# A change to a kernel

A Trainium2 kernel in raw Bass. Each change is traced through the code before it is run; then its result is given, and at the end why.

## The inputs

From the reference program:

~~~python
D_MODEL = 1024
BATCH = 1
SEQ = 512
DEPTH = 2
N_META = 16
POOL_WIDTH = D_MODEL // 2
POOL_WINDOWS = (2, 4, 8, 16)
POOL_GROUPS = len(POOL_WINDOWS)
POOL_GROUP_DIM = POOL_WIDTH // POOL_GROUPS
N_HEADS = 8
QK_NOPE_DIM = 64
QK_ROPE_DIM = 32
QK_HEAD_DIM = QK_NOPE_DIM + QK_ROPE_DIM
V_HEAD_DIM = 64
MLA_WIDTH = N_HEADS * V_HEAD_DIM
KV_LORA_RANK = 256
Q_LORA_RANK = 768
ROPE_THETA = 10000.0
NORM_EPS = 1e-6
Q_BLOCK = 128
MASK_VALUE = -1e30
IN_SPLITS = (POOL_WIDTH, POOL_WIDTH, Q_LORA_RANK, KV_LORA_RANK, QK_ROPE_DIM, MLA_WIDTH, D_MODEL, D_MODEL)
D_IN = sum(IN_SPLITS)
IN_SPLIT_POINTS = tuple(int(v) for v in np.cumsum(IN_SPLITS)[:-1])
DEPTH_2 = 1
N_ATTN_HEADS = 8
SUB_HEAD_DIM = 64
V_HEAD_DIM_2 = 2 * SUB_HEAD_DIM
ATTN_WIDTH = N_ATTN_HEADS * V_HEAD_DIM_2
LAMBDA_BASE = 0.8
LAMBDA_AMP = 0.6
LAMBDA_RATE = 0.3
LRU_WIDTH = 1024
LRU_BLOCKS = 8
LRU_BLOCK_DIM = LRU_WIDTH // LRU_BLOCKS
CONV_WIDTH = 4
CONV_PAD_LEFT = (CONV_WIDTH - 1) // 2
LRU_C = 8.0
def setup_inputs(seed=0):
    out = dict(first_inputs(seed))
    for name, value in second_inputs(seed + 1).items():
        if name != "x":
            out[name + "_2"] = value
    return out
def setup_inputs(seed=0):
    import zlib
    import numpy as np
    out = dict(_drawn_inputs(seed))
    spreads = {}
    factors = {'norm_gain': 3.384,
     'pool_scale': 7.432,
     'q_a_norm_gain': 8.0,
     'kv_a_norm_gain': 8.0,
     'q_norm_gain': 8.0,
     'k_norm_gain': 8.0,
     'b_gates_2': 47.126,
     'q_norm_gain_2': 24.272,
     'k_norm_gain_2': 12.934,
     'attn_subln_gain_2': 109.695,
     'lru_ba_2': 200.0,
     'lru_bi_2': 200.0,
     'norm2_gain_2': 9.779,
     'b_group_router_2': 34.634,
     'b_expert_router_2': 44.8,
     'norm1_gain_2': 3.254,
     'lambda_q1_2': 6.163,
     'lambda_k1_2': 5.797,
     'lambda_k2_2': 5.626,
     'conv_w_2': 27.728,
     'conv_b_2': 64.0,
     'lru_wa_2': 45.512,
     'lru_wi_2': 43.408,
     'lru_lambda_2': 41.824,
     'w_lru_o_2': 8.0}
    for name, (base, spread) in spreads.items():
        noise = np.random.default_rng([zlib.crc32(name.encode()), seed]).standard_normal(out[name].shape)
        drawn = base * np.exp(spread * noise) if base else spread * noise
        out[name] = __import__('jax').numpy.asarray(drawn.astype(out[name].dtype))
    for name, factor in factors.items():
        out[name] = (out[name] * factor).astype(out[name].dtype)
    return out
~~~

## The kernel

This version passes the check below. Parts that the changes do not touch are left out, as marked.

~~~python
import math
from contextlib import ExitStack
import numpy as np
import concourse.bass as bass
from concourse import mybir
from concourse.alu_op_type import AluOpType as ALU
F32 = mybir.dt.float32
I32 = mybir.dt.int32
F32R = mybir.dt.float32r
U32 = mybir.dt.uint32
ACT = mybir.ActivationFunctionType
AX = mybir.AxisListType
P = 128
D = 1024
DC = D // P
SEQ = 512
META = 16
T = META + SEQ
# ... lines 19 to 22 left out
NOPE, ROPE, VD = 64, 32, 64
QK = NOPE + ROPE
QR, KVR = 768, 256
QC, KC = QR // P, KVR // P
POOLW = 512
PG = POOLW // P
# ... lines 29 to 32 left out
PAD = 16
LV = 22
C_U, C_Z, C_Q, C_ROPE, C_ZM, C_GP, C_GM = 0, 512, 1024, 2048, 2080, 2592, 3616
R_L, R_A, R_B, R_R, R_S, R_X, R_M, R_W, R_P, R_Q, R_WT, R_END = (
    0, 80, 400, 720, 800, 824, 904, 968, 1032, 1112, 1176, 1184)
R_V = 1200
R_KEY, R_TOP, R_SLOT = R_A, R_A + 128, R_A + 132
R_SEL, R_TO = (R_B, R_B + 64), (R_B + 128, R_B + 192)
SLOTS = 3
SLOT_F = 4096
LOW = 2 * SLOT_F
ACCS = 4
K_IDENT, K_MASK, K_ROT2, K_ROT1, K_FREQ, K_META, K_CNT = 0, 128, 256, 384, 416, 417, 433
K_BD = K_CNT + PG * PAD
K_TIE = K_BD + P
K_LT = K_TIE + 16
K_IOTA = K_LT + P
K_TOKEN = K_IOTA + P
K_FIRST = K_TOKEN + 4
K_ONES = K_FIRST + 16
OVER = 7
# ... lines 54 to 57 left out
S = SEQ
QT = S // P
# ... lines 60 to 65 left out
GROUPS, EPG = 4, 4
EXPERTS = GROUPS * EPG
HID = 512
# ... lines 69 to 109 left out
        self.slots = {}
        self.inside = None
        self.layer, self.before = None, {}
    def mark(self, sem, label=None, by=1):
        if self.layer == 0:
            self.before.setdefault(sem.name, self.value.get(sem.name, 0))
        self.value[sem.name] = self.value.get(sem.name, 0) + by
        if label is not None:
            assert (sem.name, label, self.layer) not in self.marks, label
            self.marks[sem.name, label, self.layer] = (self.inside and self.inside[0], self.value[sem.name])
# ... lines 120 to 138 left out
    def at(self, sem, label, back=0):
        if self.known is None:
            return 1
        marks = self.known.marks
        if self.layer is not None and back and self.layer == 0:
            return self.known.before[sem.name]
        if self.layer is not None and (sem.name, label, self.layer) in marks:
            return marks[sem.name, label, self.layer - back][1]
        key = (sem.name, label, None)
        loop, v = marks[key if key in marks else (sem.name, label, LAYERS - 1)]
        return self._value(sem.name, loop, v, back)
    def slot(self, label):
        if self.known is None:
            return 0
        slots = self.known.slots
        return next(slots[label, x] for x in (self.layer, None, LAYERS - 1) if (label, x) in slots)
# ... lines 155 to 158 left out
def program(nc, a, out, known=None, debug=None):
    n = Counts(known)
    mark, at, now = n.mark, n.at, n.now
    with ExitStack() as ctx:
# ... lines 163 to 174 left out
        upad, upad_split = sb_split("upad", [P, PG, PAD + T])
        zp, zp_split = sb_split("zp", [P, PG, T])
        latent, latent_split = sb_split("latent", [P, QC + KC, T])
# ... lines 178 to 181 left out
        gate = sb("gate", [P, 2, T])
        o, o_split = sb_split("o", [P, PG, T])
        trig, trig_split = sb_split("trig", [P, 2, T])
        const = sb("const", [P, K_TIE])
        ones = sb("ones", [P, P])
        vecs = sb("vecs", [P, LAYERS * LV])
        lv = sb("lv", [P, LV])
        small = sb("small", [P, 16])
# ... lines 190 to 197 left out
        logits = sb("logits", [P, QT, GROUPS + EXPERTS])
        rt = sb("rt", [P, 1, 8])
        rows_of = sb("rows_of", [P, EXPERTS + 1], U32)
# ... lines 201 to 204 left out
        def late(k, count):
            return rope_w[:, k - K_TIE:k - K_TIE + count]
# ... lines 207 to 210 left out
        flat = latent[:, :, :].rearrange("p c t -> p (c t)")
# ... lines 212 to 250 left out
        ident, mask = const[:, K_IDENT:K_IDENT + P], const[:, K_MASK:K_MASK + P]
        xr = hres[:, :, META:T]
        h2 = h[:, :, 0:S]
# ... lines 254 to 256 left out
        h2_up = [h_split[:, c, 0:S] for c in range(DC)]
        y_up = [latent_split[:, c, 0:S] for c in range(DC)]
        y_low = [zp_split[:, c, 0:S] if c < PG else o_split[:, c - PG, 0:S] for c in range(DC)]
# ... lines 260 to 266 stand in the diff
        v2 = workf[:, 0:QT * D].rearrange("p (j n) -> p j n", j=QT)
        merged = work[:, :, 0:S]
        lru_x = latent
# ... lines 270 to 280 left out
        PAIRS = 16
        x_tok = workf[:, 0:QT * D].rearrange("p (i d) -> p i d", i=QT)
# ... lines 283 to 290 stand in the diff
        kropef_split = krope_split[:, :, :].rearrange("p c t -> p (c t)")
        x_gath = [flat[:, i * D:(i + 1) * D] for i in range(2)]
        x_up = [flat_split[:, 2 * D:3 * D], vflat[:, 0:D]]
        x_low = [flat_split[:, 3 * D:4 * D], vflat[:, D:2 * D]]
# ... lines 295 to 299 left out
        RAW, UPS, HALF_W = 5, 6, SLOT_F // 2
        raw = [ring[:, i * SLOT_F:(i + 1) * SLOT_F] for i in (2, 0, 1)] + [hres[:, :, :].rearrange("p c t -> p (c t)")[:, 0:SLOT_F],
                                                                              qkf[:, 0:SLOT_F]]
# ... lines 303 to 312 stand in the diff
        act_evacuated = sem("act_evacuated")
        dve_evacuated = sem("dve_evacuated")
        act_made = sem("act_made")
        dve_made = sem("dve_made")
        pool_made = sem("pool_made")
# ... lines 318 to 334 left out
        y_zeroed = sem("y_zeroed")
        summed = sem("summed")
        raw_loaded = [sem(f"raw_loaded{i}") for i in range(RAW)]
        w_up_made = sem("w_up_made")
        w_low_made = sem("w_low_made")
        first_half = sem("first_half")
        x_in = [sem(f"x_in{i}") for i in range(2)]
# ... lines 342 to 388 left out
        def weight(name, of=ring):
# ... lines 390 to 392 left out
        def rope_weight(of):
            return of[:, :].rearrange("p (k m) -> p k m", k=DC)
# ... lines 395 to 401 stand in the diff
        place2 = dict(zip(GRANULES2, PLACE2))
        def spent_by(name):
# ... lines 404 to 411 left out
        def weight2(name, of=ring):
# ... lines 413 to 463 left out
        def weight_up(jobs_, i):
            _, name, _ = jobs_[i]
            places = places_up(jobs_)
# ... lines 467 to 487 left out
        def columns2(name, j, of=ring):
# ... lines 489 to 493 left out
        granules = [("gate", 0), ("up", 0)]
# ... lines 495 to 498 left out
        def granule_done(i):
            kind, e = granules[i]
            return {"gate": "g", "up": "eu", "down": "y"}[kind], e
        def granule_half(i, half, of):
            k, m = (DC, HID) if granules[i][0] != "down" else (HID // P, D)
            x = up_half[(2 * i + half) % UPS] if of == "up" else \
                (raw_low if of == "low" else raw)[i % RAW][:, half * HALF_W:(half + 1) * HALF_W]
            return x.rearrange("p (k m) -> p k m", m=m)
        def columns(name, j, of=ring):
# ... lines 508 to 512 left out
        def _(sp):
# ... lines 514 to 573 left out
            for n.layer in range(LAYERS):
                for i, (name, src) in enumerate(layer_granules(n.layer)):
                    if n.layer or i >= 4:
                        load_granule(i, name, src)
                    if n.layer == LAYERS - 1 and name == "gm2":
# ... lines 579 to 581 left out
                        for x, gains in enumerate(("q_norm_gain_2", "k_norm_gain_2")):
                            sp.dma_start(gain2[:, x, :], a[gains].to_broadcast([P, SUB])).then_inc(const_loaded, 16)
# ... lines 584 to 592 left out
            for name in GRANULES2:
# ... lines 594 to 596 left out
                else:
                    last = [x for x, place in zip(LAST1, PLACE1) if place == slot][-1]
                    sp.wait_ge(psum_filled, at(psum_filled, spent_in(last)))
# ... lines 600 to 620 left out
            for i, (kind, e) in enumerate(granules):
                slot = i % RAW
                if i == SLOTS:
                    for t in range(QT):
                        sp.wait_ge(act_evacuated, at(act_evacuated, ("h_tok", t)))
                        sp.dma_start(h_rows[t * P:(t + 1) * P, :], h_tok[:, t, :]).then_inc(h_stored, 16)
                if i >= RAW:
# ... lines 628 to 637 stand in the diff
                sp.dma_start(raw[slot].rearrange("p (k m) -> p k m", k=DC if kind != "down" else HID // P),
                             a[f"w_expert_{kind}_2"][0, e].rearrange("(k p) n -> p k n", p=P))\
                    .then_inc(raw_loaded[slot], 16)
            sp.wait_ge(psum_filled, at(psum_filled, ("y", EXPERTS - 1)))
# ... lines 642 to 648 left out
            for i in range(QT):
                sp.wait_ge(combined, i + 1)
                sp.dma_start(out[0, i * P:(i + 1) * P, :], x_tok[:, i, :]).then_inc(stored, 16)
            sp.wait_ge(stored, 16 * QT)
            if debug is not None:
                sp.wait_ge(dve_evacuated, at(dve_evacuated, ("out2", DC - 1)))
# ... lines 655 to 657 left out
        def _(pe):
            jobs = []
# ... lines 660 to 663 left out
            def accumulator(label, reader):
                slot = len(jobs) % ACCS
                if len(jobs) >= ACCS:
                    for x in jobs[-ACCS]:
                        released(*x)
                jobs.append([(label, reader, n.layer)])
                n.slots[label, n.layer] = slot
                return acc[:, slot, :, :]
            def done(ins, label):
                ins.then_inc(psum_filled, 1)
                mark(psum_filled, label)
# ... lines 675 to 677 left out
            def drained():
                last = {x[1].name: x for users in jobs[-ACCS:] for x in users}
# ... lines 680 to 685 left out
            def product(label, reader, lhs, rhs, rows_=P, at_row=0, before=None):
                dst = accumulator(label, reader)
                for k, w in enumerate(lhs):
                    if before:
                        before(k)
                    for half, x in enumerate(streamed(rhs(k), label)):
                        ins = nc.tensor.matmul(dst[at_row:at_row + rows_, half, 0:x.shape[1]], w, x,
                                               start=(k == 0), stop=(k == len(lhs) - 1),
                                               skip_group_check=True)
                done(ins, label)
            def product_split(label, reader, up, low, before=None):
# ... lines 697 to 702 left out
                last, rows_ = w1.shape[1] - 1, w1.shape[2]
                for k in range(last + 1):
                    if before:
                        before(k)
                    for half, (xu, xl) in enumerate(zip(streamed(up[k], label), streamed(low[k], label))):
                        for i, (w, x) in enumerate(((w1, xu), (w1, xl), (w0, xu))):
                            ins = nc.tensor.matmul(dst[0:rows_, half, 0:x.shape[1]], w[:, k, :], x,
                                                   start=(k == 0 and i == 0), stop=(k == last and i == 2),
                                                   skip_group_check=True)
# ... lines 712 to 1039 left out
            def lru(u):
# ... lines 1041 to 1044 left out
                if d == 0:
                    pe.wait_ge(pool_made, at(pool_made, ("conv", c)))
# ... lines 1047 to 1064 left out
            for x, m in gl_yl:
                if x == "gl":
                    product3(("gl", m), dve_evacuated, h2_up, h2_low)
                else:
                    product3(("yl", m), dve_evacuated, y_up, y_low,
# ... lines 1070 to 1083 stand in the diff
            for m in range(DC):
                product3(("out2", m), dve_evacuated, m2_up, m2_low,
# ... lines 1086 to 1129 stand in the diff
            def turn_tokens(label, source):
# ... lines 1131 to 1136 stand in the diff
                if e:
                    pe.wait_ge(act_evacuated, at(act_evacuated, ("xt", e - 1)))
                    pe.wait_ge(dve_evacuated, at(dve_evacuated, ("xt", e - 1)))
                turn_tokens(("xt", e), x_gath[e % 2])
            def three(dst, up, low, w_up_, w_low_, start, stop):
                for i, (x, w) in enumerate(((up, w_up_), (low, w_up_), (up, w_low_))):
                    ins = nc.tensor.matmul(dst, x, w, start=start and i == 0, stop=stop and i == 2,
                                           skip_group_check=True)
                return ins
            def into_hidden(kind, e):
                i = granule_no[kind, e]
                x = {"gate": "g", "up": "eu"}[kind]
# ... lines 1149 to 1154 stand in the diff
                        ins = three(BANK[x], xu[:, c, :], xl[:, c, :], wu[:, k, :], wl[:, k, :], c == 0, c == DC - 1)
                    if half == 0:
                        ins.then_inc(first_half, 1)
# ... lines 1158 to 1162 left out
            def out_of_hidden(e):
                i = granule_no["down", e]
                hu, hl = (t.rearrange("p (k s) -> p k s", k=HID // P) for t in (ht_up, ht_low))
                for half in range(2):
                    pe.wait_ge(w_low_made, 2 * i + half + 1)
# ... lines 1168 to 1174 left out
                    if half == 0:
                        ins.then_inc(first_half, 1)
# ... lines 1177 to 1192 left out
            def out_of_hidden_over():
                weights_of("down+")
                for half in range(2):
                    for k in range(HID // P):
                        ins = nc.tensor.matmul(TWO["y"][:, half, :], hid_t[:, k, :],
                                               weight("down+")[:, k, half * 512:(half + 1) * 512],
                                               start=(k == 0), stop=(k == HID // P - 1))
# ... lines 1200 to 1207 stand in the diff
            def hidden_of(e):
                pe.wait_ge(dve_evacuated, at(dve_evacuated, ("eu", e)))
                if e:
# ... lines 1211 to 1235 left out
            pe.wait_ge(act_evacuated, at(act_evacuated, ("y", EXPERTS - 1)))
            tiles = pe.value_load(over_i[0:1, 0:1], min_val=0, max_val=OVER)
            with pe.If(tiles > 0):
                with pe.Fori(0, tiles) as k:
                    n.enter("over", k, 1)
                    pe.wait_ge(dve_made, at(dve_made, ("pick", "+")))
                    pe.sem_inc(held, 1)
                    for i in range(QT):
                        ins = nc.tensor.matmul(BANK["pick"][:, 0:1], picks[0][:, i, :],
                                               late(K_TOKEN + i, 1), start=(i == 0), stop=(i == QT - 1))
# ... lines 1246 to 1248 left out
                    pe.wait_ge(act_evacuated, at(act_evacuated, ("xt", "+")))
# ... lines 1250 to 1258 left out
        def _(act):
# ... lines 1260 to 1268 left out
            nc.scalar.activation(cosT, krope[NOPE:QK, 1, :], ACT.Sin, scale=-1.0,
                                 bias=small[NOPE:QK, 0:1]).then_inc(act_made, 1)
# ... lines 1271 to 1538 left out
            def result2(label):
                act.wait_ge(psum_filled, at(psum_filled, label))
                return acc[:, n.slot((label)), 0, :]
            def evacuated(ins, label):
                ins.then_inc(act_evacuated, 1)
                mark(act_evacuated, label)
            def made(ins, label):
                ins.then_inc(act_made, 1)
                mark(act_made, label)
# ... lines 1548 to 1656 left out
            def lru_gates(u):
# ... lines 1658 to 1667 left out
                evacuated(nc.scalar.activation(tmp[1], acc[:, slot, 1, :], ACT.Tanh, scale=0.5,
                                               bias=half_bias[:, b:b + 1]), ("lru", u))
                act.wait_ge(dve_made, at(dve_made, ("lru_z", u)))
                if u >= 4:
                    act.wait_ge(dve_made, at(dve_made, ("lru_y", lru_units[u - 4][1])))
# ... lines 1673 to 1679 left out
            def lru_upper(c):
                act.wait_ge(dve_made, at(dve_made, ("lru_y", c)))
# ... lines 1682 to 1707 left out
            for x, m in gl_yl[1:]:
                if x == "gl":
                    gate2(("gl", m), DC + m, DC + m)
                    if m > 1:
                        weights2_upper(job_no2["gl", m] + 2)
# ... lines 1713 to 1736 stand in the diff
                                               ACT.Copy), label)
            def gated(tag):
# ... lines 1739 to 1741 left out
            def results(over, row):
# ... lines 1743 to 1745 left out
                          ("y", over))
                act.wait_ge(act_evacuated, at(act_evacuated, ("y", over)))
# ... lines 1748 to 1771 stand in the diff
                evacuated(nc.scalar.activation(x_up[e % 2], acc[:, 1, :, :].rearrange("p a b -> p (a b)"), ACT.Copy),
                          ("xt", e))
# ... lines 1774 to 1783 left out
            def expert_out(e):
                act.wait_ge(psum_filled, at(psum_filled, ("y", e)))
                if e:
                    act.wait_ge(y_main, 16 * e)
                evacuated(nc.scalar.activation(y_out, acc[:, 2, :, :].rearrange("p a b -> p (a b)"), ACT.Copy),
# ... lines 1789 to 1799 stand in the diff
                j = 2 * granule_no["gate", e + 1]
                weights_up(j + 2)
# ... lines 1802 to 1817 left out
            act.wait_ge(y_main, 16 * EXPERTS)
# ... lines 1819 to 1830 left out
        def _(dve):
# ... lines 1832 to 1836 left out
            def chain(ins):
                ins.then_inc(dve_step, 1)
                mark(dve_step)
                dve.wait_ge(dve_step, now(dve_step))
            def made(ins, label):
                ins.then_inc(dve_made, 1)
                mark(dve_made, label)
            def evacuated(ins, label):
                ins.then_inc(dve_evacuated, 1)
                mark(dve_evacuated, label)
# ... lines 1847 to 1914 left out
                evacuated(nc.vector.tensor_copy(sin_tok[:, :, half_:], src[:, 1, :, half_:]), "trig")
# ... lines 1916 to 2178 left out
            def result2(label):
                dve.wait_ge(psum_filled, at(psum_filled, label))
                return acc[:, n.slot((label)), 0, :]
# ... lines 2182 to 2358 left out
            for x, m in gl_yl[1:]:
# ... lines 2360 to 2363 left out
                weighed(("yl", m), ("gl", m), m, gate[:, m % 2, 0:S])
                dve.wait_ge(dve_evacuated, at(dve_evacuated, ("yl", m)))
# ... lines 2366 to 2391 stand in the diff
            evacuated(nc.vector.tensor_reduce(logits[:, :, :], src, AX.X, ALU.add), "logits_tok")
            dve.wait_ge(dve_evacuated, at(dve_evacuated, "logits_tok"))
# ... lines 2394 to 2409 left out
            chain(nc.vector.tensor_reduce(R[:, R_S:R_S + 20], four, AX.X, ALU.max))
            made(tt(r(R_X, 20, 4), four, spread(R[:, R_S:R_S + 20], 4), ALU.subtract), "shifted")
# ... lines 2412 to 2417 stand in the diff
            chain(nc.vector.reciprocal(R[:, R_S:R_S + 20], R[:, R_S:R_S + 20]))
# ... lines 2419 to 2451 stand in the diff
                evacuated(tt(x_low[e % 2], acc[:, 1, :, :].rearrange("p a b -> p (a b)"), x_up[e % 2].bitcast(F32),
                             ALU.subtract), ("xt", e))
# ... lines 2454 to 2457 left out
            def hidden_low(e):
                dve.wait_ge(act_evacuated, at(act_evacuated, ("ht", e)))
# ... lines 2460 to 2470 stand in the diff
                j = 2 * granule_no["gate", e + 1]
                weights_low(j + 2)
# ... lines 2473 to 2485 left out
            places = r(R_Q, QT, 16)
# ... lines 2487 to 2547 left out
                    made(nc.vector.tensor_copy(rows_of[:, 0:1], acc[:, 3, 1, 0:1]), ("rows_of", "+"))
# ... lines 2549 to 2562 left out
        def _(pool):
# ... lines 2564 to 2569 left out
            def chain(ins):
                ins.then_inc(pool_step, 1)
                mark(pool_step)
                pool.wait_ge(pool_step, now(pool_step))
# ... lines 2574 to 2597 left out
            for n.layer in range(LAYERS):
# ... lines 2599 to 2620 left out
                for g in range(PG):
# ... lines 2622 to 2640 left out
                    ins.then_inc(pool_made, 1)
# ... lines 2642 to 2650 left out
            def weights2_lower(i):
                label, name, j = JOBS_2[i]
                pool.wait_ge(act_made, at(act_made, ("wup",) + label))
                nc.gpsimd.tensor_tensor(columns2(name, j, ring_split), columns2(name, j), weight2_up(i).bitcast(F32),
                                        ALU.subtract).then_inc(pool_made, 1)
                mark(pool_made, ("wlow",) + label)
            for c in range(DC):
# ... lines 2658 to 2661 left out
                else:
                    pool.wait_ge(pool_made, at(pool_made, ("conv", c - 1)))
# ... lines 2664 to 2673 left out
                nc.gpsimd.tensor_tensor(lru_x[:, c, 0:S], y, z, ALU.add).then_inc(pool_made, 1)
                mark(pool_made, ("conv", c))
            for c in range(DC):
                pool.wait_ge(act_evacuated, at(act_evacuated, ("lg", c)))
                nc.gpsimd.tensor_tensor(gelu[c], gelu[c], inv2, ALU.mult).then_inc(pool_made, 1)
                mark(pool_made, ("lgs", c))
            pool.wait_ge(dve_made, at(dve_made, ("lru_y", DC - 1)))
            chain(nc.gpsimd.memset(padf[:, 0:D], 0.0))
# ... lines 2682 to 2689 stand in the diff
                nc.gpsimd.indirect_dma_start(x_gath[e % 2], None, h_rows,
                                             bass.IndirectOffsetOnAxis(rows_of[:, e:e + 1], 0)).then_inc(x_in[e % 2], 16)
            pool.wait_ge(dve_made, at(dve_made, "over"))
            tiles = pool.value_load(over_i[0:1, 0:1], min_val=0, max_val=OVER)
            with pool.If(tiles > 0):
                with pool.Fori(0, tiles) as k:
                    n.enter("over", k, 1)
                    pool.wait_ge(dve_made, at(dve_made, ("rows_of", "+")))
                    pool.sem_inc(held, 1)
                    nc.gpsimd.indirect_dma_start(x_gath[0], None, h_rows,
                                                 bass.IndirectOffsetOnAxis(rows_of[:, 0:1], 0)).then_inc(x_gathered, 16)
# ... lines 2701 to 2734 left out
~~~

## The check

Each version is built for the chip and then run in the instruction-level simulator with its race detector on. The run must end, and the outputs must be finite and agree with the reference within bounds. A version can fail by a data race, a semaphore race, a deadlock, NaN or inf, wrong values, a read of memory that it has not written, or a refusal by the build. The simulator fills memory that was never written with NaN and refuses most reads of bytes that still belong to an earlier tile.

## Change 1, to the kernel above

~~~diff
--- before.py
+++ after.py
@@ -260,7 +260,7 @@
         m2_up = [qk_split[:, c, 0:S] for c in range(DC)]
         m2_low = [work_split[:, c, 0:S] for c in range(DC)]
         logits_row = v[:, 0, :]
-        squared_tok = [flat[:, i * D:(i + 1) * D] for i in range(QT)]
+        squared2 = [latent[:, c, 0:S] for c in range(DC)]
         inv_tok = rt[:, 0, 0:QT]
         q2, k2 = qk[:, 0:DC, 0:S], qk[:, DC:, 0:S]
         workf = work[:, :, :].rearrange("p c t -> p (c t)")
@@ -283,8 +283,9 @@
         h_tok = qkf[:, 0:QT * D].rearrange("p (i d) -> p i d", i=QT)
         returned = qkf[:, 0:8 * D].rearrange("p (i d) -> p i d", i=8)
         zpf = zp[:, :, :].rearrange("p c t -> p (c t)")
-        picks = [trig[:, :, :].rearrange("p c t -> p (c t)")[:, i * 512:(i + 1) * 512]
-                 .rearrange("p (i s) -> p i s", i=QT) for i in range(2)]
+        picks, picks_whole = ([x[:, :, :].rearrange("p c t -> p (c t)")[:, i * 512:(i + 1) * 512]
+                               .rearrange("p (i s) -> p i s", i=QT) for i in range(2)] for x in (trig, trig_split))
+        R_whole = o_split[:, :, :].rearrange("p c t -> p (c t)")
         vtok = v[:, :, :].rearrange("p c t -> p (c t)")
         flat_split = latent_split[:, :, :].rearrange("p c t -> p (c t)")
         kropef = krope[:, :, :].rearrange("p c t -> p (c t)")
@@ -303,10 +304,11 @@
         raw_low = [ring_split[:, i * SLOT_F:(i + 1) * SLOT_F] for i in (2, 0, 1)] \
             + [x[:, :, :].rearrange("p c t -> p (c t)")[:, 0:SLOT_F] for x in (hres_split, qk_split)]
         h_halves, qk_halves = (x[:, :, :].rearrange("p c t -> p (c t)") for x in (h_split, qk_split))
-        up_half = [h_halves[:, 0:HALF_W], h_halves[:, HALF_W:2 * HALF_W],
-                   qk_halves[:, DC * T:DC * T + HALF_W], qk_halves[:, DC * T + HALF_W:DC * T + 2 * HALF_W],
+        up_half = [qk_halves[:, DC * T:DC * T + HALF_W], qk_halves[:, DC * T + HALF_W:DC * T + 2 * HALF_W],
                    zp_split[:, :, :].rearrange("p c t -> p (c t)")[:, 0:HALF_W],
-                   upad_split[:, :, :].rearrange("p c t -> p (c t)")[:, 0:HALF_W]]
+                   upad_split[:, :, :].rearrange("p c t -> p (c t)")[:, 0:HALF_W],
+                   h_halves[:, 0:HALF_W], h_halves[:, HALF_W:2 * HALF_W]]
+        EARLY_SPLITS = 4
         R = o[:, :, :].rearrange("p c t -> p (c t)")
         acc = ctx.enter_context(nc.psum_tensor("acc", [P, ACCS, 2, 512], F32))
         psum_filled = sem("psum_filled")
@@ -395,7 +397,7 @@
         GRANULES2 = ([f"{x}{i}" for x in ("q", "k", "v", "lx", "lg") for i in range(4)]
                      + ["lru0", "ga0", "ao0", "ga1", "ao1", "ga2", "lru1", "ao2", "ga3", "ao3", "gl0", "lo0", "gl1",
                         "lo1", "gl2", "lo2", "gl3", "lo3", "xo0", "xo1", "xo2", "xo3"])
-        PLACE2 = [0, 1, 2, 3] * 5 + [0, 1, 2, 3, 1, 2, 0, 3, 1, 2, 3, 0, 1, 2, 3, 0, 1, 2, 3, 0, 1, 2]
+        PLACE2 = [0, 1, 2, 3] * 5 + [0, 1, 2, 3, 1, 2, 0, 3, 1, 2, 3, 0, 1, 2, 0, 3, 1, 2, 0, 1, 3, 2]
         WIDE = 2 * P
         COLS2 = {f"{x}{i}": 1024 * j + WIDE * i
                  for j, x in enumerate(("q", "k", "v", "lx", "lg", "ga", "gl")) for i in range(4)}
@@ -628,10 +630,11 @@
                     label = granule_done(i - RAW)
                     sp.wait_ge(psum_filled, at(psum_filled, label))
                 elif slot < SLOTS:
-                    sp.wait_ge(psum_filled, at(psum_filled, (("gl", DC - 1), ("out2", 5), ("out2", DC - 1))[slot]))
+                    sp.wait_ge(psum_filled, at(psum_filled, (("gl", DC - 1), ("out2", 3), ("out2", DC - 1))[slot]))
                 elif slot == SLOTS:
                     sp.wait_ge(psum_filled, at(psum_filled, ("x_tok", QT - 1)))
                     sp.wait_ge(dve_made, at(dve_made, ("h3", DC - 1)))
+                    sp.wait_ge(x_in[0], 16)
                 else:
                     sp.wait_ge(h_stored, 16 * QT)
                     sp.wait_ge(x_in[0], 16)
@@ -1070,14 +1073,14 @@
                              before=(lambda k: pe.wait_ge(dve_made, at(dve_made, ("ylow", k)))) if m == 0 else None)
             def router_product(dst, k):
                 pe.wait_ge(dve_made, at(dve_made, ("h3", k)))
+                if k == DC - 1:
+                    pe.wait_ge(dve_evacuated, at(dve_evacuated, ("out2", DC - 1)))
                 r = SPAN * (k % 4)
                 return nc.tensor.matmul(dst[r:r + GROUPS + EXPERTS, 0, :], router[:, k, :], h2[:, k, :], start=(k < 4),
                                         stop=(k >= 4), skip_group_check=True)
             def x_turn(i):
-                dst = accumulator(("x_tok", i), dve_evacuated if i < QT - 1 else act_evacuated)
+                dst = accumulator(("x_tok", i), act_evacuated)
                 dst = dst.rearrange("p a b -> p (a b)")
-                if i == 0:
-                    pe.wait_ge(dve_evacuated, at(dve_evacuated, ("out2", DC - 1)))
                 for c in range(DC):
                     ins = nc.tensor.transpose(dst[:, c * P:(c + 1) * P], xr[:, c, i * P:(i + 1) * P], ident)
                 done(ins, ("x_tok", i))
@@ -1086,44 +1089,60 @@
                          before=(lambda k: pe.wait_ge(dve_made, at(dve_made, ("m2low", k)))) if m == 0 else None)
                 if m == DC - 3:
                     to_logits = accumulator("logits", dve_evacuated)
+                    jobs[-1].append(("ss_2", act_evacuated, n.layer))
+                    n.slots["ss_2", n.layer] = n.slots["logits", n.layer]
                     for k in range(4):
                         router_product(to_logits, k)
-            x_turn(0)
-            for k in range(4, DC):
-                ins = router_product(to_logits, k)
-            done(ins, "logits")
-            x_turn(1)
+            def norm_sums(of, begin):
+                for i in range(QT):
+                    ins = nc.tensor.matmul(to_logits[:, 1, i:i + 1], of[:, i * P:(i + 1) * P], ones[:, 0:1],
+                                           start=begin, stop=not begin, skip_group_check=True)
+                return ins
+            def h_turn(dst, i, chunks):
+                for c in chunks:
+                    ins = nc.tensor.transpose(dst[:, c * P:(c + 1) * P], h2[:, c, i * P:(i + 1) * P], ident)
+                return ins
+            def h_rows_turn(i):
+                dst = accumulator(("h_tok", i), act_evacuated).rearrange("p a b -> p (a b)")
+                done(h_turn(dst, i, range(DC)), ("h_tok", i))
+            for k in range(4, DC - 1):
+                router_product(to_logits, k)
+            first_rows = accumulator(("h_tok", 0), act_evacuated).rearrange("p a b -> p (a b)")
+            pe.wait_ge(pool_made, at(pool_made, "norm_sum"))
+            norm_sums(squared2[0], True)
+            h_turn(first_rows, 0, range(DC - 1))
+            done(router_product(to_logits, DC - 1), "logits")
+            pe.wait_ge(act_made, at(act_made, ("sq2", DC - 1)))
+            done(norm_sums(squared2[DC - 1], False), "ss_2")
+            done(h_turn(first_rows, 0, [DC - 1]), ("h_tok", 0))
+            jobs.append(jobs[-ACCS])
             dst = accumulator("logits_tok", dve_evacuated)
             pe.wait_ge(dve_evacuated, at(dve_evacuated, "logits"))
             for i in range(QT):
                 ins = nc.tensor.transpose(dst[:, 0, i * P:(i + 1) * P], logits_row[:, i * P:(i + 1) * P], ident)
             done(ins, "logits_tok")
-            x_turn(2)
-            x_turn(3)
-            for i in range(QT):
-                dst = accumulator(("h_tok", i), act_evacuated).rearrange("p a b -> p (a b)")
-                for c in range(DC):
-                    ins = nc.tensor.transpose(dst[:, c * P:(c + 1) * P], h2[:, c, i * P:(i + 1) * P], ident)
-                done(ins, ("h_tok", i))
+            for i in range(1, QT):
+                h_rows_turn(i)
+            x_turn(0)
+            dst = accumulator("places", dve_evacuated)
             pe.wait_ge(dve_made, at(dve_made, "chosen"))
-            dst = accumulator("places", dve_evacuated)
-            chosen = R[:, R_M:R_M + 64]
-            for i in range(QT):
-                for j in range(i + 1):
-                    lhs = late(K_LT, P) if j == i else ones[:, :]
-                    nc.tensor.matmul(dst[:, 0, 16 * i:16 * i + 16], lhs, chosen[:, 16 * j:16 * j + 16],
-                                     start=(j == 0), stop=(j == i))
-            for j in range(QT):
-                ins = nc.tensor.matmul(dst[:, 0, 64:80], ones[:, :], chosen[:, 16 * j:16 * j + 16],
-                                       start=(j == 0), stop=(j == QT - 1))
+            chosen = R[:, R_M:R_M + 80]
+            for shift in range(QT + 1):
+                ins = nc.tensor.matmul(dst[:, 0, 16 * shift:80], ones[:, :] if shift else late(K_LT, P),
+                                       chosen[:, 0:80 - 16 * shift], start=(shift == 0), stop=(shift == QT),
+                                       skip_group_check=True)
             done(ins, "places")
+            x_turn(1)
             dst = accumulator("rows_of", dve_evacuated)
             for j in range(2):
                 pe.wait_ge(dve_made, at(dve_made, ("pick", j)))
                 for i in range(QT):
-                    ins = nc.tensor.matmul(dst[:, 0, 0:EXPERTS], picks[j][:, i, :], R[:, R_TO[j] + 16 * i:R_TO[j] + 16 * i + 16],
+                    ins = nc.tensor.matmul(dst[:, 0, 0:EXPERTS], picks_whole[j][:, i, :],
+                                           R_whole[:, R_TO[j] + 16 * i:R_TO[j] + 16 * i + 16],
                                            start=(j == 0 and i == 0), stop=(j == 1 and i == QT - 1))
             done(ins, "rows_of")
+            x_turn(2)
+            x_turn(3)
             drained()
             BANK = {"g": acc[:, 0, 0, :], "eu": acc[:, 0, 1, :], "ht": acc[:, 3, 0, :], "pick": acc[:, 3, 1, :]}
             TWO = {"xt": acc[:, 1, :, :], "y": acc[:, 2, :, :]}
@@ -1131,6 +1150,8 @@
                 for c in range(DC):
                     ins = nc.tensor.transpose(TWO["xt"].rearrange("p a b -> p (a b)")[:, c * P:(c + 1) * P],
                                               source[:, c * P:(c + 1) * P], ident)
+                    if label == ("xt", 0) and c == DC // 2 - 1:
+                        done(ins, ("xt_half", 0))
                 done(ins, label)
             def turn_expert(e):
                 pe.wait_ge(x_in[e % 2], 16 * (e // 2 + 1))
@@ -1149,6 +1170,8 @@
                 xu, xl = (t[e % 2].rearrange("p (k s) -> p k s", k=DC) for t in (x_up, x_low))
                 for half in range(2):
                     pe.wait_ge(w_low_made, 2 * i + half + 1)
+                    if (kind, e) == ("gate", 0):
+                        pe.wait_ge(dve_evacuated, at(dve_evacuated, ("xt_half" if half == 0 else "xt", 0)))
                     wu, wl = granule_half(i, half, "up"), granule_half(i, half, "low")
                     for k in range(DC // 2):
                         c = half * DC // 2 + k
@@ -1200,8 +1223,9 @@
                 done(ins, ("y", "+"))
                 freed("down+")
             def gate_of(e):
-                pe.wait_ge(act_evacuated, at(act_evacuated, ("xt", e)))
-                pe.wait_ge(dve_evacuated, at(dve_evacuated, ("xt", e)))
+                if e:
+                    pe.wait_ge(act_evacuated, at(act_evacuated, ("xt", e)))
+                    pe.wait_ge(dve_evacuated, at(dve_evacuated, ("xt", e)))
                 if e:
                     pe.wait_ge(act_evacuated, at(act_evacuated, ("g", e - 1)))
                 into_hidden("gate", e)
@@ -1713,24 +1737,50 @@
                 else:
                     weights2_upper(job_no2["yl", m] + 2)
                     merged2_upper(m)
+            def weights_up(j):
+                if j >= 2 * len(granules):
+                    return
+                i, half = divmod(j, 2)
+                if half == 0:
+                    act.wait_ge(raw_loaded[i % RAW], 16 * (i // RAW + 1))
+                if j < 2:
+                    act.wait_ge(dve_made, at(dve_made, ("lru_y", DC - 1)))
+                elif j == 2:
+                    act.wait_ge(psum_filled, at(psum_filled, ("yl", DC - 1)))
+                elif j == 3:
+                    act.wait_ge(y_zeroed, 16 * OVER)
+                elif j < UPS:
+                    act.wait_ge(psum_filled, at(psum_filled, "logits"))
+                    act.wait_ge(psum_filled, at(psum_filled, ("h_tok", QT - 1)))
+                elif j >= UPS and half:
+                    act.wait_ge(psum_filled, at(psum_filled, granule_done((j - UPS) // 2)))
+                elif j >= UPS:
+                    act.wait_ge(first_half, (j - UPS) // 2 + 1)
+                nc.scalar.activation(granule_half(i, half, "up"), granule_half(i, half, "raw"), ACT.Copy)\
+                    .then_inc(w_up_made, 1)
             for m in range(DC):
                 weights2_upper(job_no2["out2", m] + 2)
-            nc.scalar.activation(small[:, 14:15], small[:, 1:2], ACT.Sqrt)
+                if m >= 3 and m - 3 < EARLY_SPLITS:
+                    weights_up(m - 3)
+                act.wait_ge(dve_evacuated, at(dve_evacuated, ("out2", m)))
+                made(nc.scalar.activation(squared2[m], xr[:, m, :], ACT.Square), ("sq2", m))
+                if m == DC - 2:
+                    nc.scalar.activation(small[:, 14:15], small[:, 1:2], ACT.Sqrt)
             def both(label):
                 act.wait_ge(psum_filled, at(psum_filled, label))
                 return acc[:, n.slot((label)), :, :].rearrange("p a b -> p (a b)")
+            act.wait_ge(psum_filled, at(psum_filled, "ss_2"))
+            evacuated(nc.scalar.activation(inv_tok, acc[:, n.slot(("ss_2")), 0, 0:QT], ACT.Sqrt, scale=1.0 / D,
+                                           bias=small[:, 1:2]), "ss_2")
+            act.wait_ge(dve_made, at(dve_made, "inv_tok"))
             for i in range(QT):
-                made(nc.scalar.activation(squared_tok[i], both(("x_tok", i)), ACT.Square, accum_out=inv_tok[:, i:i + 1]), ("sq2", i))
-            act.wait_ge(act_made, at(act_made, ("sq2", QT - 1)))
-            made(nc.scalar.activation(inv_tok, inv_tok, ACT.Sqrt, scale=1.0 / D, bias=small[:, 1:2]), "ss_2")
-            evacuated(nc.scalar.activation(x_tok[:, QT - 1, :], both(("x_tok", QT - 1)), ACT.Copy), ("x_tok", QT - 1))
-            act.wait_ge(dve_made, at(dve_made, "shifted"))
-            made(nc.scalar.activation(R[:, R_X:R_X + 80], R[:, R_X:R_X + 80], ACT.Exp), "shares")
-            for i in range(QT):
-                if i == 0:
-                    act.wait_ge(dve_made, at(dve_made, "inv_tok"))
                 evacuated(nc.scalar.activation(h_tok[:, i, :], both(("h_tok", i)), ACT.Copy, scale=inv_tok[:, i:i + 1]),
                           ("h_tok", i))
+            for i in range(QT):
+                evacuated(nc.scalar.activation(x_tok[:, i, :], both(("x_tok", i)), ACT.Copy), ("x_tok", i))
+                if i == 1:
+                    act.wait_ge(dve_made, at(dve_made, "shifted"))
+                    made(nc.scalar.activation(R[:, R_X:R_X + 80], R[:, R_X:R_X + 80], ACT.Exp), "shares")
             def turned(label):
                 act.wait_ge(psum_filled, at(psum_filled, label))
                 evacuated(nc.scalar.activation(x_exp, acc[:, 1, :, :].rearrange("p a (k s) -> p (a k) s", s=P),
@@ -1748,24 +1798,13 @@
                 act.sem_inc(held, 1)
                 act.dma_start(y_rows[bass.ds(row, P), :], y_out).then_inc(y_stored, 16)
                 mark(y_stored, ("y", over), 16)
-            def weights_up(j):
-                if j >= 2 * len(granules):
+            def expert_turned(e):
+                if e == 0:
+                    act.wait_ge(psum_filled, at(psum_filled, ("xt_half", e)))
+                    evacuated(nc.scalar.activation(x_up[e][:, 0:HID], acc[:, 1, 0, :], ACT.Copy), ("xt_half", e))
+                    act.wait_ge(psum_filled, at(psum_filled, ("xt", e)))
+                    evacuated(nc.scalar.activation(x_up[e][:, HID:], acc[:, 1, 1, :], ACT.Copy), ("xt", e))
                     return
-                i, half = divmod(j, 2)
-                if half == 0:
-                    act.wait_ge(raw_loaded[i % RAW], 16 * (i // RAW + 1))
-                if j < 2:
-                    act.wait_ge(psum_filled, at(psum_filled, "logits"))
-                    act.wait_ge(psum_filled, at(psum_filled, ("h_tok", QT - 1)))
-                elif j == 5:
-                    act.wait_ge(y_zeroed, 16 * OVER)
-                elif j >= UPS and half:
-                    act.wait_ge(psum_filled, at(psum_filled, granule_done((j - UPS) // 2)))
-                elif j >= UPS:
-                    act.wait_ge(first_half, (j - UPS) // 2 + 1)
-                nc.scalar.activation(granule_half(i, half, "up"), granule_half(i, half, "raw"), ACT.Copy)\
-                    .then_inc(w_up_made, 1)
-            def expert_turned(e):
                 act.wait_ge(psum_filled, at(psum_filled, ("xt", e)))
                 if e >= 2:
                     act.wait_ge(psum_filled, at(psum_filled, ("eu", e - 2)))
@@ -1789,11 +1828,9 @@
                           ("y", e))
                 act.wait_ge(act_evacuated, at(act_evacuated, ("y", e)))
                 act.dma_start(y_rows[e * P:(e + 1) * P, :], y_out).then_inc(y_main, 16)
-            for j in range(4):
+            for j in range(EARLY_SPLITS, UPS):
                 weights_up(j)
             expert_turned(0)
-            for j in range(4, 6):
-                weights_up(j)
             expert_turned(1)
             expert_gated(0)
             for e in range(EXPERTS - 1):
@@ -2366,26 +2403,29 @@
                 made(tt(merged[:, m, :], merged[:, m, :], gate[:, m % 2, 0:S], ALU.add), ("mg2", m))
                 weights2_lower(job_no2["yl", m] + 2)
                 merged2_lower(m)
+            def weights_low(j):
+                i, half = divmod(j, 2)
+                dve.wait_ge(w_up_made, j + 1)
+                nc.vector.tensor_tensor(granule_half(i, half, "low"), granule_half(i, half, "raw"),
+                                        granule_half(i, half, "up").bitcast(F32), ALU.subtract).then_inc(w_low_made, 1)
             for m in range(DC):
                 evacuated(stt(out=xr[:, m, :], in0=result2(("out2", m)), scalar=0.5, in1=xr[:, m, :],
                               op0=ALU.mult, op1=ALU.add), ("out2", m))
                 dve.wait_ge(dve_evacuated, at(dve_evacuated, ("out2", m)))
                 made(ts(h2[:, m, :], xr[:, m, :], vec2[:, V_N2 + m:V_N2 + m + 1], None, ALU.mult), ("h3", m))
                 weights2_lower(job_no2["out2", m] + 2)
+                if m >= 3 and m - 3 < EARLY_SPLITS:
+                    weights_low(m - 3)
+                if m == DC - 2:
+                    nc.vector.memset(R[:, R_M + 64:R_M + 80], 0.0)
+                    nc.vector.memset(rows_of[:, EXPERTS:], 0)
             def r(at_, *dims):
                 x = R[:, at_:at_ + math.prod(dims)]
                 return x if len(dims) == 1 else x.rearrange("p (a b) -> p a b", a=dims[0])
             def spread(x, count):
                 return x.unsqueeze(2).to_broadcast([P, x.shape[1], count])
             evacuated(nc.vector.tensor_copy(logits_row, result2("logits")), "logits")
-            def x_copy(i):
-                dve.wait_ge(act_made, at(act_made, ("sq2", i)))
-                slot = n.slot(("x_tok", i))
-                evacuated(nc.vector.tensor_copy(x_tok[:, i, :], acc[:, slot, :, :].rearrange("p a b -> p (a b)")),
-                          ("x_tok", i))
-            for i in range(QT - 1):
-                x_copy(i)
-            dve.wait_ge(act_made, at(act_made, "ss_2"))
+            dve.wait_ge(act_evacuated, at(act_evacuated, "ss_2"))
             made(nc.vector.reciprocal(inv_tok, inv_tok), "inv_tok")
             dve.wait_ge(dve_made, at(dve_made, "inv_tok"))
             src = result2("logits_tok").rearrange("p (i g n) -> p i n g", i=QT, g=4)[:, :, 0:GROUPS + EXPERTS, :]
@@ -2412,6 +2452,26 @@
             chain(ts(R[:, R_R:R_R + 16], R[:, R_R:R_R + 16], 0.5, None, ALU.is_lt))
             chain(ts(R[:, R_R + 16:R_R + 80], R[:, R_R + 16:R_R + 80], 1.5, None, ALU.is_lt))
             made(tt(r(R_M, 16, 4), r(R_R + 16, 16, 4), spread(R[:, R_R:R_R + 16], 4), ALU.mult), "chosen")
+            dve.wait_ge(dve_made, at(dve_made, "chosen"))
+            ids = late(K_FIRST, 16).unsqueeze(1).to_broadcast([P, QT, 16])
+            chain(tt(r(R_KEY, QT, 16), r(R_M, QT, 16), ids, ALU.mult))
+            chain(nc.vector.tensor_reduce(R[:, R_TOP:R_TOP + 4], r(R_KEY, QT, 16), AX.X, ALU.max))
+            chain(tt(r(R_SEL[0], QT, 16), r(R_KEY, QT, 16), spread(R[:, R_TOP:R_TOP + 4], 16), ALU.is_equal))
+            chain(tt(R[:, R_SEL[1]:R_SEL[1] + 64], R[:, R_M:R_M + 64], R[:, R_SEL[0]:R_SEL[0] + 64], ALU.subtract))
+            by_choice = [P, 2, QT, 16]
+            chain(tt(R_whole[:, R_TO[0]:R_TO[0] + 128].rearrange("p (j i e) -> p j i e", j=2, i=QT),
+                     R[:, R_SEL[0]:R_SEL[0] + 128].rearrange("p (j i e) -> p j i e", j=2, i=QT),
+                     late(K_TOKEN, 4).unsqueeze(1).unsqueeze(3).to_broadcast(by_choice), ALU.mult))
+            src = result2("places")
+            chain(tt(r(R_KEY, 2, 64), r(R_SEL[0], 2, 64), src[:, 0:64].unsqueeze(1).to_broadcast([P, 2, 64]), ALU.mult))
+            chain(nc.vector.tensor_reduce(R[:, R_SLOT:R_SLOT + 8], r(R_KEY, 8, 16), AX.X, ALU.add))
+            def pick(dst, place):
+                iota = late(K_IOTA, P).unsqueeze(1).to_broadcast([P, QT, P])
+                return tt(dst, iota, place.to_broadcast([P, QT, P]), ALU.is_equal)
+            for j in range(2):
+                made(pick(picks_whole[j], R[:, R_SLOT + 4 * j:R_SLOT + 4 * j + 4].unsqueeze(2)), ("pick", j))
+            evacuated(nc.vector.tensor_copy(R[:, R_P:R_P + 80], src[:, 0:80]), "places")
+            evacuated(nc.vector.tensor_copy(rows_of[:, 0:EXPERTS], result2("rows_of")[:, 0:EXPERTS]), "rows_of")
             dve.wait_ge(act_made, at(act_made, "shares"))
             chain(tt(R[:, R_X + 16:R_X + 80], R[:, R_X + 16:R_X + 80], R[:, R_R + 16:R_R + 80], ALU.mult))
             chain(nc.vector.tensor_reduce(R[:, R_S:R_S + 20], r(R_X, 20, 4), AX.X, ALU.add))
@@ -2419,33 +2479,16 @@
             chain(tt(r(R_S + 4, 4, 4), r(R_S + 4, 4, 4), spread(R[:, R_S:R_S + 4], 4), ALU.mult))
             chain(tt(r(R_W, 16, 4), r(R_X + 16, 16, 4), spread(R[:, R_S + 4:R_S + 20], 4), ALU.mult))
             chain(tt(R[:, R_W:R_W + 64], R[:, R_W:R_W + 64], R[:, R_M:R_M + 64], ALU.mult))
-            ids = late(K_FIRST, 16).unsqueeze(1).to_broadcast([P, QT, 16])
-            chain(tt(r(R_KEY, QT, 16), r(R_M, QT, 16), ids, ALU.mult))
-            chain(nc.vector.tensor_reduce(R[:, R_TOP:R_TOP + 4], r(R_KEY, QT, 16), AX.X, ALU.max))
-            chain(tt(r(R_SEL[0], QT, 16), r(R_KEY, QT, 16), spread(R[:, R_TOP:R_TOP + 4], 16), ALU.is_equal))
-            chain(tt(R[:, R_SEL[1]:R_SEL[1] + 64], R[:, R_M:R_M + 64], R[:, R_SEL[0]:R_SEL[0] + 64], ALU.subtract))
-            tokens = spread(late(K_TOKEN, 4), 16)
-            for j in range(2):
-                chain(tt(r(R_TO[j], QT, 16), r(R_SEL[j], QT, 16), tokens, ALU.mult))
-            src = result2("places")
-            evacuated(nc.vector.tensor_copy(R[:, R_P:R_P + 80], src[:, 0:80]), "places")
-            dve.wait_ge(dve_evacuated, at(dve_evacuated, "places"))
-            def pick(dst, place):
-                iota = late(K_IOTA, P).unsqueeze(1).to_broadcast([P, QT, P])
-                return tt(dst, iota, place.to_broadcast([P, QT, P]), ALU.is_equal)
-            for j in range(2):
-                chain(tt(R[:, R_KEY:R_KEY + 64], R[:, R_SEL[j]:R_SEL[j] + 64], R[:, R_P:R_P + 64], ALU.mult))
-                chain(nc.vector.tensor_reduce(R[:, R_SLOT + 4 * j:R_SLOT + 4 * j + 4], r(R_KEY, QT, 16), AX.X, ALU.add))
-                made(pick(picks[j], R[:, R_SLOT + 4 * j:R_SLOT + 4 * j + 4].unsqueeze(2)), ("pick", j))
-            evacuated(nc.vector.tensor_copy(rows_of[:, 0:EXPERTS], result2("rows_of")[:, 0:EXPERTS]), "rows_of")
-            dve.wait_ge(dve_evacuated, at(dve_evacuated, "rows_of"))
-            made(nc.vector.memset(rows_of[:, EXPERTS:], 0), "rows_of")
-            def weights_low(j):
-                i, half = divmod(j, 2)
-                dve.wait_ge(w_up_made, j + 1)
-                nc.vector.tensor_tensor(granule_half(i, half, "low"), granule_half(i, half, "raw"),
-                                        granule_half(i, half, "up").bitcast(F32), ALU.subtract).then_inc(w_low_made, 1)
+            for j in range(EARLY_SPLITS, UPS):
+                weights_low(j)
             def expert_low(e):
+                if e == 0:
+                    for half, label in enumerate(("xt_half", "xt")):
+                        dve.wait_ge(act_evacuated, at(act_evacuated, (label, e)))
+                        t = slice(half * HID, (half + 1) * HID)
+                        evacuated(tt(x_low[e][:, t], acc[:, 1, half, :], x_up[e][:, t].bitcast(F32), ALU.subtract),
+                                  (label, e))
+                    return
                 dve.wait_ge(act_evacuated, at(act_evacuated, ("xt", e)))
                 if e >= 2:
                     dve.wait_ge(psum_filled, at(psum_filled, ("eu", e - 2)))
@@ -2460,11 +2503,7 @@
                 if e:
                     dve.wait_ge(psum_filled, at(psum_filled, ("y", e - 1)))
                 evacuated(tt(ht_low, acc[:, 3, 0, :], ht_up.bitcast(F32), ALU.subtract), ("ht", e))
-            for j in range(4):
-                weights_low(j)
             expert_low(0)
-            for j in range(4, 6):
-                weights_low(j)
             expert_low(1)
             expert_hidden(0)
             for e in range(EXPERTS - 1):
@@ -2682,8 +2721,17 @@
             for k in range(OVER):
                 pool.dma_start(y_rows[(EXPERTS + k) * P:(EXPERTS + k + 1) * P, :], padf[:, 0:D])\
                     .then_inc(y_zeroed, 16)
+            for c in range(1, DC - 1):
+                if c == 1:
+                    pool.wait_ge(act_made, at(act_made, ("sq2", 0)))
+                pool.wait_ge(act_made, at(act_made, ("sq2", c)))
+                ins = nc.gpsimd.tensor_tensor(squared2[0], squared2[0], squared2[c], ALU.add)
+                if c < DC - 2:
+                    chain(ins)
+            ins.then_inc(pool_made, 1)
+            mark(pool_made, "norm_sum")
             pool.wait_ge(h_stored, 16 * QT)
-            pool.wait_ge(dve_made, at(dve_made, "rows_of"))
+            pool.wait_ge(dve_evacuated, at(dve_evacuated, "rows_of"))
             for e in range(EXPERTS):
                 if e >= 2:
                     pool.wait_ge(psum_filled, at(psum_filled, ("xt", e - 2)))
~~~

### Trace

1. Hunks in order.
- `squared_tok` becomes `squared2`, which is `latent[:, c, 0:S]`.
- `picks_whole` and `R_whole` are F32R views of trig and o.
- `up_half` is reordered and `EARLY_SPLITS = 4` is added.
- `PLACE2`'s tail is permuted. The SP waits for slots 1 and 3 change.
- PE: `router_product` gains a wait. x_turn now has an ACT reader. "ss_2" joins the logits accumulator. `norm_sums`, `h_turn`, a duplicated job and a shifted places sum are new, and rows_of uses F32R.
- Expert 0's turn is split in halves.
- ACT: weights_up moves earlier, squares are taken per chunk, "ss_2" is read from PSUM, and h_tok comes before x_tok.
- DVE: low splits come earlier, two memsets are added, and the pick chain is reordered.
- Pool: the sum of squares 0..6 is added and the rows_of wait changes.

2. `PLACE2`. A granule is 8 x 256 = 2048 elements, half of `SLOT_F`, so places 0 and 1 are taken to be ring slot 0 and places 2 and 3 ring slot 1. The new tail puts xo0..xo3 at 0, 1, 3, 2. Does `("out2", 3)` cover slot 0? xo1 feeds out2 2 and 3, and nothing later uses places 0 or 1. Slot 1 waits for out2 7. The old tail had xo2 at place 1, which matches the old wait on out2 5. The numbering agrees.

3. Early splits. weights_up(0..3) run at m = 3..6. At m = 5, j = 2 waits `raw_loaded[1]`, whose load waits for out2 3. The upper weights of out2 3 were issued by ACT at m = 1, so there is no cycle. j = 2 writes zp, last read as y_low by the yl products, and waits for yl 7. j = 3 writes upad after `y_zeroed` reaches 112, and Pool issues those DMAs before its new sums. Jobs 0 and 1 rest on `("lru_y", DC - 1)`; the earlier uses of that region are in lines left out.

4. Accumulator slots. Let out2 0 be index 0.
- out2 2 is index 2, slot 2. logits is index 6, slot 2. out2 6 and 7 are 7 and 8. h_tok 0 is 9.
- `jobs.append(jobs[-ACCS])` puts the logits job again at index 10. logits_tok is 11, slot 3, and releases out2 6.
- h_tok 1 is 12, h_tok 2 is 13, and h_tok 3 is 14, slot 2, which releases both logits and ss_2.
- x_tok 0 is 15, places 16, x_tok 1 17, rows_of 18, x_tok 2 19, and x_tok 3 20, slot 0, after places is evacuated.
- The duplicate keeps slot 2 alive until its readers finish.

5. Does the new order deadlock? ACT takes h_tok 0..3, x_tok 0 and 1, then "shifted". PE needs "chosen" before places. The printed DVE lines reach "chosen" before the wait on "shares". rows_of needs the picks and ACT's evacuation of h_tok 3, and x_tok 3 needs only the places evacuation. No loop appears.

6. Squares. ACT writes `squared2[m]` after `("out2", m)` on DVE, hence after the yl products that read latent. Pool adds c = 1..6 into chunk 0 with a chain between adds, and the last carries "norm_sum". PE waits on that, then on `("sq2", 7)`. The total is chunks 0..7, once each.

7. Where does the norm sum land, and where is it read? PE writes `nc.tensor.matmul(to_logits[:, 1, i:i + 1], of[...], ones[:, 0:1], ...)`, i.e. half 1, columns 0..3, of slot 2. ACT reads `acc[:, n.slot(("ss_2")), 0, 0:QT]`, and `n.slots["ss_2", n.layer] = n.slots["logits", n.layer]` gives that same slot 2. The index after it is half 0. Each half is 512 fp32, one 2 KiB bank, so the read is in another bank from the sums.

8. What does half 0 hold there? `router_product` writes rows r to r + 19 of each 32-row span (`SPAN` is in lines left out; 32 fits four groups), with all 512 tokens in the columns. Its columns 0..3 are partial router logits of tokens 0..3. The remaining rows keep out2 2's product, written by the same slot's index-2 job in half 0. All bytes were written before, so no uninitialised read arises.

9. Consequence. ACT computes Sqrt of `x / 1024 + small[:, 1:2]`. Router logits and out2 products are signed sums, while the bias appears to be the norm epsilon, about 1e-6. Over 128 rows and four columns, many inputs are negative, and their square root is NaN. DVE's `reciprocal(inv_tok, inv_tok)` keeps NaN. h_tok uses `scale=inv_tok[:, i:i + 1]`, so whole token rows become NaN, and the routing logits may too. No later line replaces inv_tok.

10. A second effect of the same index: DVE's `tensor_copy(logits_row, result2("logits"))` reads half 0 after "logits", and ACT's read waits only for "ss_2". Nothing orders the two reads. The Trainium skill's PSUM page says that even reads by two engines in one bank and quadrant collide on the chip. No bytes are changed by either, and whether the simulator's detector counts read against read is not shown.

11. Places sum. Shift 0 writes columns 0..79 with `late(K_LT, P)`. Shift s adds ones times `chosen[:, 0:80 - 16 * s]` at column 16s. Block b therefore gets blocks 0..b-1 whole, and block 4 gets all four, given zeros in `R[:, 968:984]`. The memset at m = 6 writes those; they alias y_low chunk 5, already consumed by yl. R_W is written only after `result2("places")`.

12. Pick chain. SEL is 400..527, TO 528..655, KEY 80..207, TOP 208..211, SLOT 212..219: no overlap. The token product has three free dims, within three 3-D patterns. The F32R operands are written through the F32R views, and they hold 0/1 and small token numbers.

13. Expert 0 halves. PE marks xt_half after chunk 3. ACT copies bank 0, then bank 1, and DVE follows each. `gate_of(0)` replaces its waits by those in `into_hidden`, where the DVE waits imply ACT's copies. This closes.

14. Weighing. The half mismatch is certain on every schedule and puts negative numbers under a square root, so NaN is the expected first failure. A reported bank conflict between the two reads is the alternative; finite wrong values would need all the inputs to be positive. Forecast: NaN from inv_tok.

Verdict before the run: it produces NaN or inf (chance of passing: 3 in 100).

### Result

The version failed with a data race.

~~~text
PsumBankConflict: PSUM bank conflict (core 0): Activation READ(acc) and the earlier DVE READ(acc) both use PSUM bank 4, partitions 0-31, and nothing orders them: the earlier instruction is DVE instruction #1480 and engine Activation is only synchronized with DVE instructions through #1479.
Prior Instruction I-17606 : DVE TensorCopy wait:S[psum_filled]>=587 out=[dt.float32@v_set:[[2560, 128], [1, 512]]] in=[dt.float32@acc_set+2048:[[4096, 128], [1, 512]]]  update:S[dve_evacuated]++1
Current Instruction I-14055 : ACT Activation wait:S[psum_filled]>=588 out=[dt.float32@rt_set:[[8, 128], [1, 4]]] in=[dt.float32@acc_set+2048:[[4096, 128], [1, 4]], dt.float32@small_set+1:[[16, 128], [1, 1]], 0.0009765625, 0] func=ActivationFunctionType.Sqrt  update:S[act_evacuated]++1
  Fi
~~~

## Trying a fix

Steps 7 and 10 found this. ACT I-14055 and DVE I-17606 both read `acc_set+2048`, bank 4, unordered; the sums are in bank 5. Read half 1. Further fault: each column's `start=True` clears bank 5's earlier written-bits, so chunk 7 overwrites columns 0..2; finish each column before the next.

~~~diff
--- before.py
+++ after.py
@@ -1094,8 +1094,9 @@
                     for k in range(4):
                         router_product(to_logits, k)
-            def norm_sums(of, begin):
+            def norm_sums(chunks):
                 for i in range(QT):
-                    ins = nc.tensor.matmul(to_logits[:, 1, i:i + 1], of[:, i * P:(i + 1) * P], ones[:, 0:1],
-                                           start=begin, stop=not begin, skip_group_check=True)
+                    for k, of in enumerate(chunks):
+                        ins = nc.tensor.matmul(to_logits[:, 1, i:i + 1], of[:, i * P:(i + 1) * P], ones[:, 0:1],
+                                               start=(k == 0), stop=(k == len(chunks) - 1), skip_group_check=True)
                 return ins
             def h_turn(dst, i, chunks):
@@ -1110,9 +1111,8 @@
             first_rows = accumulator(("h_tok", 0), act_evacuated).rearrange("p a b -> p (a b)")
             pe.wait_ge(pool_made, at(pool_made, "norm_sum"))
-            norm_sums(squared2[0], True)
             h_turn(first_rows, 0, range(DC - 1))
             done(router_product(to_logits, DC - 1), "logits")
             pe.wait_ge(act_made, at(act_made, ("sq2", DC - 1)))
-            done(norm_sums(squared2[DC - 1], False), "ss_2")
+            done(norm_sums([squared2[0], squared2[DC - 1]]), "ss_2")
             done(h_turn(first_rows, 0, [DC - 1]), ("h_tok", 0))
             jobs.append(jobs[-ACCS])
@@ -1771,5 +1771,5 @@
                 return acc[:, n.slot((label)), :, :].rearrange("p a b -> p (a b)")
             act.wait_ge(psum_filled, at(psum_filled, "ss_2"))
-            evacuated(nc.scalar.activation(inv_tok, acc[:, n.slot(("ss_2")), 0, 0:QT], ACT.Sqrt, scale=1.0 / D,
+            evacuated(nc.scalar.activation(inv_tok, acc[:, n.slot(("ss_2")), 1, 0:QT], ACT.Sqrt, scale=1.0 / D,
                                            bias=small[:, 1:2]), "ss_2")
             act.wait_ge(dve_made, at(dve_made, "inv_tok"))
~~~

ACT now reads bank 5 while DVE reads bank 4, and the square root takes non-negative sums. Each column adds chunk 0, holding chunks 0..6, and chunk 7 before the next `start` clears the bits; finished data stay. Both waits still precede the sums, and `psum_filled` keeps its count. The remaining risk is a fault that the conflict hid, in the early splits, the F32R pick operands or left-out users of their regions. A pass is more likely than not. Chance of passing: 76 in 100.

The patched version passed the check.

The run confirms that the four edits together pass the check; the patched version was not run on a chip. The patch cures both faults, but neither the half index nor the regrouped sums ran alone, so no run shows the second fault by itself. It gives up the early round over `squared2[0]`: all eight norm matmuls now follow `("sq2", DC - 1)`. A `start` on the first column of that round alone would be another mend that keeps it.

## Why change 1 failed

The case turns on the rule, on the Trainium skill's PUSM page "PSUM — Partial Sum Buffer", that two engines may not be in one bank and quadrant at once, reads included. Before the change "logits" had DVE as its one reader, and where ACT and DVE both read an x_tok slot, `dve.wait_ge(act_made, at(act_made, ("sq2", i)))` put them in order.

The second fault rests on the same page's zero-region rule: a start clears the bits of the whole bank in the quadrants it writes, and keeps the data. A finished column is therefore safe from its neighbour's start, and an unfinished one is not.

A chip would be harmed too. Overlapping reads raise `PSUM_COLLISION` and can return wrong data. Even without overlap, ACT would take square roots of signed router or projection values (not run).

The trace in hindsight. Steps 7 and 8 found the wrong half, and step 10 found the exact unordered pair. Step 10 then left open "whether the simulator's detector counts read against read". The stated check includes a race detector, and the PSUM page counts reads against reads, so the conflict deserved first place. It is met at ACT's read, before any NaN could travel. Step 14 ranked the arithmetic consequence above it, and no run showed NaN.

Step 6 is false in "The total is chunks 0..7, once each". It took `start=begin` to act per column. That holds for column 3, whose bit no later start clears; columns 0 to 2 keep chunk 7 alone. The printed loop and the zero-region rule showed this. The patched version does not have this fault.

Step 13 also misnames its banks: `acc[:, 1, 0, :]` and `acc[:, 1, 1, :]` are the halves of slot 1, banks 2 and 3, not banks 0 and 1. Its argument about the waits does not depend on those names. Step 1 says that two memsets are added on DVE, but only the one over `R` is new; the one over `rows_of[:, EXPERTS:]` is moved up from the end of the pick chain.

To carry over. When a new result shares a PSUM slot with an old one, compare the half written with the half read, and look for two engines that can access one bank and quadrant with nothing to order them, reads against reads included. Where several columns of one bank accumulate in interleaved rounds, count the `start=True` matmuls, since each clears the bits of the whole bank in the quadrants it writes.
